# A change to a kernel

A Trainium2 kernel in Tile. Each change is traced through the code before it is run; then its result is given, and at the end why.

## The inputs

From the reference program:

~~~python
D_MODEL = 2048
BATCH = 1
SEQ = 128
DEPTH = 2
DEC_BATCH = 1
DEC_SEQ = 256
PAST_LEN = 128
GRID_W = 64
HEAD_DIM = 128
N_GROUPS = 4
GROUP_W = D_MODEL // N_GROUPS
GROUP_HEADS = GROUP_W // HEAD_DIM
NORM_EPS = 1e-6
NEG_INF = -1e30
LRU_W = GROUP_W
LRU_BLOCKS = GROUP_HEADS
LRU_BLOCK = LRU_W // LRU_BLOCKS
LRU_C = 8.0
CONV_W = 4
CONV_PAD = (1, 2)
NA_HEADS = GROUP_HEADS
NA_ROWS = 8
NA_COLS = 16
NA_QC = 16
NA_KC = 32
GQA_HEADS = GROUP_HEADS
GQA_KV_HEADS = 2
KV_W = GQA_KV_HEADS * HEAD_DIM
ROPE_THETA = 10000.0
Q_BLOCK = 128
ML_HEADS = GROUP_HEADS
ML_CHUNK = 64
IN_LAYOUT = (
    ('lru_x', LRU_W), ('lru_gate', LRU_W),
    ('na_q', GROUP_W), ('na_k', GROUP_W), ('na_v', GROUP_W), ('na_gate', GROUP_W),
    ('gqa_q', GROUP_W), ('gqa_k', KV_W), ('gqa_v', KV_W), ('gqa_gate', GROUP_W),
    ('ml_q', GROUP_W), ('ml_k', GROUP_W), ('ml_v', GROUP_W), ('ml_o', GROUP_W), ('ml_gate', GROUP_W),
    ('ml_if', 4 * ML_HEADS),
)
~~~

The reference program's inputs, by name, type and shape:

~~~text
x_prompt: float32 [1, 128, 2048]
x_sample: float32 [1, 256, 2048]
cache_na_k: float32 [1, 2, 128, 4, 128]
cache_na_v: float32 [1, 2, 128, 4, 128]
cache_gqa_k: float32 [1, 2, 128, 2, 128]
cache_gqa_v: float32 [1, 2, 128, 2, 128]
state_lru: float32 [1, 2, 2, 512]
state_mlstm_C: float32 [1, 2, 2, 4, 128, 128]
state_mlstm_n: float32 [1, 2, 2, 4, 128]
state_mlstm_m: float32 [1, 2, 2, 4]
c: float32 [1, 2048]
c_ctx: float32 [2048]
norm_w: float32 [2, 2048]
ada_w: float32 [2, 2048, 6144]
ada_b: float32 [2, 6144]
w_in: float32 [2, 2048, 7184]
lru_conv_w: float32 [2, 4, 512]
lru_conv_b: float32 [2, 512]
lru_wr: float32 [2, 2, 4, 128, 128]
lru_br: float32 [2, 2, 512]
lru_wi: float32 [2, 2, 4, 128, 128]
lru_bi: float32 [2, 2, 512]
lru_lambda: float32 [2, 2, 512]
na_rpb: float32 [2, 4, 15, 31]
gqa_qnorm: float32 [2, 128]
gqa_knorm: float32 [2, 128]
ml_gate_b: float32 [2, 16]
ml_out_norm: float32 [2, 512]
w_out: float32 [2, 2048, 2048]
final_norm_w: float32 [2048]
~~~

## The kernel

This version passes the check below. Parts that the changes do not touch are left out, as marked.

~~~python
from contextlib import ExitStack
import numpy as np
import concourse.bass as bass
import concourse.tile as tile
from concourse import mybir
from concourse._compat import with_exitstack
F32 = mybir.dt.float32
F32R = mybir.dt.float32r
AF = mybir.ActivationFunctionType
OP = mybir.AluOpType
AX = mybir.AxisListType
D = 2048
KC = D // 128
TP, TS = 128, 256
T = TP + TS
DEPTH = 2
TC_ARGS = dict(auto_bufs=True)
IN_DIM = 7184
EPS = 1e-6
# ... lines 20 to 22 left out
COL = dict(lru_x=0, lru_gate=512, na_q=1024, na_k=1536, na_v=2048, na_gate=2560, gqa_q=3072,
           gqa_k=3584, gqa_v=3840, gqa_gate=4096, ml_q=4608, ml_k=5120, ml_v=5632, ml_o=6144,
# ... lines 25 to 34 left out
for _name, _w in (("c", 32), ("norm", 32), ("fnorm", 16), ("ada_b", 96), ("conv_w", 32), ("conv_b", 8),
# ... lines 36 to 41 left out
def shape_consts():
    a = np.zeros((128, CC_W), np.float32)
    p = np.arange(128)
    def put(name, v):
        a[:, CC[name][0]:CC[name][1]] = v
    put("ident", np.eye(128))
# ... lines 48 to 50 left out
    put("mf", np.where(p[:, None] > p[None, :], BIG, 0.0))
    put("mb", np.where(p[:, None] < p[None, :], BIG, 0.0))
    qc, kc = p % 64, np.arange(64)
    st = np.clip(qc - 8, 0, 48)[:, None]
    put("nam", np.where((kc[None] >= st) & (kc[None] < st + 16), 0.0, NEG))
    inv = np.float32(10000.0) ** (-np.arange(32, dtype=np.float32) / np.float32(32))
    t = np.arange(256)
    ang = [(q.astype(np.float32)[:, None] * inv).astype(np.float32) for q in (t // 64, t % 64)]
    cos = np.concatenate([np.cos(ang[0]), np.cos(ang[0]), np.cos(ang[1]), np.cos(ang[1])], 1)
    sin = np.concatenate([-np.sin(ang[0]), np.sin(ang[0]), -np.sin(ang[1]), np.sin(ang[1])], 1)
    put("cos", cos.reshape(2, 128, 128).transpose(1, 0, 2).reshape(128, 256))
    put("sin", sin.reshape(2, 128, 128).transpose(1, 0, 2).reshape(128, 256))
    return a
@with_exitstack
def tile_hybrid_step(ctx: ExitStack, tc: tile.TileContext, I, O):
    nc = tc.nc
    ps_space = bass.MemoryType.PSUM
    consts = ctx.enter_context(tc.tile_pool(name="consts", bufs=1))
    big = ctx.enter_context(tc.tile_pool(name="big", bufs=1))
    wts = ctx.enter_context(tc.tile_pool(name="wts", bufs=1))
    lay = ctx.enter_context(tc.tile_pool(name="lay", bufs=1))
    wrk = ctx.enter_context(tc.tile_pool(name="wrk", bufs=1))
    pacc = ctx.enter_context(tc.tile_pool(name="pacc", bufs=1, space=ps_space))
    pscr = ctx.enter_context(tc.tile_pool(name="pscr", bufs=1, space=ps_space))
    pada = ctx.enter_context(tc.tile_pool(name="pada", bufs=1, space=ps_space))
# ... lines 76 to 87 stand in the diff
    WSW = 9999
    PRE = {0: True, 1: False}
    KG = {0: [2, 2, 2, 2, 4, 4], 1: [8, 8]}
    START = "PxPPxPPxPPxrPwwDDDD"
    clock = dict(now=0.0, due=0.0)
    deferred = []
    backlog = []
    def defer(dt, fn):
        deferred.append([clock["now"] + dt, fn])
    def run_deferred(force=False):
        while True:
# ... lines 99 to 105 left out
    def scr(name="s"):
        return pscr.tile([128, 512], F32, name=name, tag="s", bufs=2)
    def w(i, name):
        return wrk.tile([128, 512], F32, name=name, tag=f"w{i}", bufs=1)
    def sm(i, n, name):
        return wrk.tile([128, n], F32, name=name, tag=f"m{i}", bufs=2)
    cst = consts.tile([128, CC_W], F32, name="cst")
    prm = consts.tile([128, PP_W], F32, name="prm")
    nc.sync.dma_start(prm[:, :PP_1], I["prm"][:, :PP_1])
    def load_consts():
        nc.sync.dma_start(cst[:, CC["u"][0]:], I["cst"][:, CC["u"][0]:])
        nc.sync.dma_start(prm[:, PP_1:], I["prm"][:, PP_1:])
    def C(n):
        return cst[:, CC[n][0]:CC[n][1]]
    def P(n, l=None, parts=2):
        a, b = PP[n]
        if l is None:
            return prm[:, a:b]
        s = (b - a) // parts
        return prm[:, a + l * s:a + (l + 1) * s]
    ident = C("ident")
# ... lines 127 to 132 stand in the diff
    xl = [None] * KC
    mod = consts.tile([128, DEPTH, 48, 2], F32, name="mod")
    Amul = consts.tile([128, DEPTH, 16, 2], F32, name="Amul")
    lowest = consts.tile([128, 1], F32, name="lowest")
    nc.gpsimd.memset(lowest, -3.0e38)
    nabias = consts.tile([128, 640], F32, name="nabias")
    nc.gpsimd.memset(nabias, 0.0)
    SEG = ((0, TP), (TP, T))
    def act(out, in_, f, bias=0.0, scale=1.0, accum=None):
        if accum is None:
            return nc.scalar.activation(out, in_, f, bias=bias, scale=scale)
        return nc.scalar.activation(out, in_, f, bias=bias, scale=scale, accum_out=accum)
    def stt(out, a, s, b, op0, op1):
        return nc.vector.scalar_tensor_tensor(out, a, s, b, op0=op0, op1=op1)
    scond = consts.tile([128, 16, 2], F32, name="scond")
    cview = P("c").rearrange("p (k c) -> p k c", c=2)
    act(scond, cview, AF.Tanh, scale=0.5)
    stt(scond, scond, 1.0, cview, OP.add, OP.mult)
    nc.vector.tensor_scalar(scond, scond, 0.5, None, op0=OP.mult)
    def log_sigmoid(out, x, n, tagbase):
        t0 = sm(tagbase, n, "ls0")
        t1 = sm(tagbase + 1, n, "ls1")
        t2 = sm(tagbase + 2, n, "ls2")
        stt(t0, x, -1.0, x, OP.mult, OP.min)
        act(t0, t0, AF.Exp)
        nc.vector.tensor_scalar(t1, t0, 2.0, None, op0=OP.add)
# ... lines 159 to 162 left out
        for d in (13, 11, 9, 7, 5, 3):
            stt(t2, t2, 1.0 / d, t1, OP.add, OP.mult)
        stt(t2, t2, 1.0, t0, OP.add, OP.mult)
        nc.vector.tensor_scalar(t0, x, 0.0, None, op0=OP.min)
        stt(out, t2, -2.0, t0, OP.mult, OP.add)
# ... lines 168 to 174 left out
    def setup_params():
        log_sigmoid(ls4, P("lam"), 16, 0)
# ... lines 177 to 181 left out
    ada_acc = dict(done=0)
    last_ev = {}
    def order(later, earlier):
        tc.add_manual_dep(later, earlier.name,
                          mybir.DependencyInfo(mybir.DependencyClass.NoSync, mybir.DependencyReason.DATA),
                          reason="issue order")
    def traced(fn):
        bb = nc.cur_bb.bb
        n = len(bb.instructions)
        fn()
        return bb.instructions[n:]
    def critical(fn):
        for ins in traced(fn):
            if ins.engine == mybir.EngineType.DVE:
                last_ev["v"] = ins
# ... lines 197 to 221 left out
    def ada_pe(it):
        t = it["t"]
        raw = it["raw"]
        if t == 0:
            ada_acc["pe"] = scr("adap")
        ps = ada_acc["pe"]
        for kk in range(2):
            k = 2 * t + kk
            nc.tensor.matmul(ps[0:2, :], scond[:, k, :], raw[:, kk, :], start=k == 0, stop=k == KC - 1)
        if it["stop"]:
            row = w(0, "adarow")
            act(row[0:2, :], ps[0:2, :], AF.Copy)
            pt = scr("adat")
            for q in range(4):
                nc.tensor.transpose(pt[:, 2 * q:2 * q + 2], row[0:2, q * 128:(q + 1) * 128], ident[0:2, 0:2])
            for i, j0 in enumerate((0, 16)):
                nc.vector.tensor_copy(mod[:, 0, j0:j0 + 2, :], pt[:, 4 * i:4 * i + 4].rearrange("p (q c) -> p q c", c=2))
                ada_final_mod(0, j0, 2)
            ada_acc["done"] += 1
    def shifted(it, fn):
        p = tc.cur_priority
        tc.cur_priority = p + LOW
        fn()
        tc.cur_priority = p + (tc.cur_priority - p - LOW)
    def ada_dve(it):
        raw = it["raw"]
        def piece(c, o):
            it["left"] -= 1
            if it["start"] and c + o == 0:
                ada_acc["part"] = wrk.tile([128, 4, 2, D // OW], F32, name="part", tag="part", bufs=2)
            part = ada_acc["part"]
            jj = it["j"] - it["j0"]
            g = it["kb"] * NOP + o
            src = raw[:, o * OW:(o + 1) * OW]
            if c == 0:
                junk = wrk.tile([128, OW], mybir.dt.bfloat16, name="ajunk", tag="ajunk", bufs=1)
            else:
                junk = src
            d = nc.vector.scalar_tensor_tensor(junk, src, 1.0, sb(c, g * OW, OW),
                                           op0=OP.mult, op1=OP.mult, accum_out=part[:, jj, c, g:g + 1])
            if EVO and "v" in last_ev:
                order(d.ins, last_ev["v"])
            if it["stop"] and it["left"] == 0:
                l, j0, nj = it["l"], it["j0"], it["nj"]
                nc.vector.reduce_sum(mod[:, l, j0:j0 + nj, :], part[:, 0:nj], axis=AX.X)
                ada_final_mod(l, j0, nj)
                ada_acc["done"] += 1
        it["left"] = 2 * NOP
        for o in range(NOP):
            for c in range(2):
                backlog.append(lambda c=c, o=o: piece(c, o))
    rbc = wts.tile([128, T], F32, name="rbc")
    epsc = consts.tile([128, 1], F32, name="epsc")
# ... lines 275 to 281 stand in the diff
        else:
# ... lines 283 to 324 stand in the diff
        act(xh[k], cat[:, k, :], AF.Copy)
        nc.vector.tensor_sub(xl[k], cat[:, k, :], xh[k].bitcast(F32))
    S = {}
    HOLDS = dict(na_k="br_mlstm", na_v="br_lru", gqT="br_na")
    def six(name):
        while any(g.__name__ == HOLDS.get(name) for g in fillers):
            advance()
        return wts.tile([128, 1560], F32, name=name, tag="six", bufs=3)
    def cm(t):
# ... lines 334 to 341 left out
    def gate_in(chunk, ps):
        th = wrk.tile([128, T], F32, name="gth", tag="t15", bufs=3)
        act(th, ps[:, :T], AF.Tanh, scale=0.5)
        if chunk in cat_state:
            stt(th, th, 1.0, ps[:, :T], OP.add, OP.mult)
            stt(cat[:, chunk, :], th, 0.5, cat[:, chunk, :], OP.mult, OP.mult)
        else:
            stt(cat[:, chunk, :], th, 1.0, ps[:, :T], OP.add, OP.mult)
        mark(chunk)
    def branch_in(chunk, src):
        if chunk in cat_state:
            stt(cat[:, chunk, :], src, 0.5, cat[:, chunk, :], OP.mult, OP.mult)
        else:
            act(cat[:, chunk, :], src, AF.Copy)
        mark(chunk)
    def mark(chunk):
        cat_state[chunk] = cat_state.get(chunk, 0) + 1
    def lazy(key, view, alloc):
        def get():
            if key not in S:
                S[key] = alloc(key)
            return view(S[key])
        return get
    def copy_out(pairs, scale=1.0, done=None, n=4):
        def f(l, nb, ps, summed):
            for dst, src in pairs(nb, ps):
                if not summed:
                    nc.vector.tensor_add(dst, src, dst)
                    if scale != 1.0:
# ... lines 371 to 389 left out
        if nb in cat_state:
# ... lines 391 to 439 left out
    def load_lay():
        if lay_seq:
            src, n = lay_seq.pop(0)
# ... lines 443 to 451 left out
    def br_mlstm(l):
# ... lines 453 to 465 left out
        pb = scr("pb")
# ... lines 467 to 483 left out
        for h in range(4):
# ... lines 485 to 492 left out
            M = [wrk.tile([128, T], F32, name=f"M{d}", tag=f"M{d}", bufs=1) for d in range(2)]
# ... lines 494 to 508 left out
            for d in range(2):
                gp, g1, g2 = (g4[:, d, t, h:h + 1] for t in range(3))
                ml_ = M[d][:, 127:128] if d == 0 else M[d][:, 0:1]
                raw = M[d][:, 256:384] if d == 0 else M[d][:, 128:256]
# ... lines 513 to 515 left out
                for t, gt in enumerate((gp, g1, g2)):
                    ts = slice(t * 128, (t + 1) * 128)
# ... lines 518 to 556 left out
            def read_out(t):
                dn = den[:, t::3]
                ts = slice(t * 128, (t + 1) * 128)
# ... lines 560 to 590 left out
            for t in range(3):
                ts = slice(t * 128, (t + 1) * 128)
# ... lines 593 to 595 left out
            for t in range(3):
                ts = slice(t * 128, (t + 1) * 128)
# ... lines 598 to 607 left out
    def br_lru(l):
# ... lines 609 to 621 left out
        for g in range(4):
# ... lines 623 to 629 left out
            for d in range(2):
# ... lines 631 to 634 left out
                cs = slice(ci, ci + 1)
# ... lines 636 to 695 left out
    def br_na(l):
# ... lines 697 to 699 left out
        for h in range(4):
# ... lines 701 to 703 left out
            bias = nabias
            nc.gpsimd.tensor_tensor(bias[:, 128:512].rearrange("p (j c) -> p j c", j=6), rb,
                                    C("nam")[:, None, :].to_broadcast([128, 6, 64]), op=OP.add)
            s0, s1 = scr("s0"), scr("s1")
# ... lines 708 to 728 left out
    def br_gqa(l):
        gq = S["gqa_q"]
        kk = S["gqa_k"]
# ... lines 732 to 778 left out
        for h in range(4):
# ... lines 780 to 782 left out
            s0, s1 = scr("s0"), scr("s1")
            q0, q1 = qT[:, h, 128:256], qT[:, h, 256:384]
            nc.tensor.matmul(s0[:, 0:128], qT[:, h, 0:TP], kT[:, kv, 0:TP], start=True, stop=True)
            nc.tensor.matmul(s0[:, 128:384], q0, kT[:, kv, TP:T], start=True, stop=True)
            nc.tensor.matmul(s0[:, 384:512], q0, kvc[:, 0:128], start=True, stop=True)
            nc.tensor.matmul(s1[:, 0:128], q1, kvc[:, 0:128], start=True, stop=True)
            nc.tensor.matmul(s1[:, 128:384], q1, kT[:, kv, TP:T], start=True, stop=True)
            EP = wrk.tile([128, 128], F32, name="EP", tag="ktm", bufs=1)
            E0, E1 = w(0, "E0")[:, 0:384], w(1, "E1")[:, 0:384]
            nm, ssum = sm(5, 3, "nm"), sm(6, 3, "ssum")
            for i, (e, s) in enumerate(((EP, s0[:, 0:128]), (E0, s0[:, 128:512]), (E1, s1[:, 0:384]))):
                nc.vector.reduce_max(nm[:, i:i + 1], s, axis=AX.X, negate=True)
                act(e, s, AF.Exp, bias=nm[:, i:i + 1], accum=ssum[:, i:i + 1])
            vs = slice(kv * 128, (kv + 1) * 128)
            yield from attn_tail(8 + h, (EP, E0, E1), ssum, 256, 0, 0, 128,
                                 gv[:, 0, vs], (gv[:, 1, vs], gv[:, 2, vs]), kvc[:, 128:256])
    fillers = []
    def start(fn):
        return lambda l: fillers.append(fn(l))
    gk_get = lazy("gqa_k", lambda t: t, lambda key: wts.tile([128, 3, 256], F32, name="gqa_k", tag="gqa_k", bufs=1))
    def cm_group(name, get, scale=1.0):
        pairs = lambda nb, ps: [(get()[:, nb, :], ps[:, :T])]
        return ("cm", [(name, 512)], pairs, copy_out(pairs, scale))
    def tm_group(cols, pairs, done=None):
        return ("tm", cols, pairs, copy_out(pairs, 1.0, done, 3))
    def lru_pairs(nb, ps):
        return [(lru_get()[:, nb, 1:129], ps[:, 0:TP]), (lru_get()[:, nb, 132:388], ps[:, TP:T])]
    G = {
        "vif": tm_group([("gqa_v", 256), ("ml_if", 16)],
# ... lines 812 to 817 left out
        "lru_x": ("cm", [("lru_x", 512)], lru_pairs, copy_out(lru_pairs, 1.0, start(br_lru))),
        "na_q": cm_group("na_q", lazy("na_q", cm, six), SC),
        "na_k": cm_group("na_k", lazy("na_k", cm, six)),
        "na_v": tm_group([("na_v", 512)], lambda nb, ps: [(nav_get()[:, nb, :], ps)], start(br_na)),
        "gqa_q": tm_group([("gqa_q", 512)], lambda nb, ps: [(gq_get()[:, nb, :], ps)], start(br_gqa)),
        "gqa_k": tm_group([("gqa_k", 256)], lambda nb, ps: [(gk_get()[:, nb, :], ps[:, 0:256])]),
        "ml_o": ("cm", [("ml_o", 512)], lambda nb, ps: [(cat[:, 12 + nb, :], ps[:, :T])], mlo),
        "ml_gate": ("cm", [("ml_gate", 512)], None, mlgate),
        "lru_gate": ("cm", [("lru_gate", 512)], lambda nb, ps: [(cat[:, nb, :], ps[:, :T])], lrugate),
        "na_gate": ("cm", [("na_gate", 512)], None, gate_evac(4)),
        "gqa_gate": ("cm", [("gqa_gate", 512)], None, gate_evac(8)),
    }
    xold = {}
# ... lines 831 to 849 stand in the diff
    EARLY = {0: ["vif", "ml_q", "ml_k", "ml_o", "lru_gate", "ml_v", "lru_x", "na_q", "gqa_k"],
             1: ["vif", "ml_q", "ml_k", "ml_o", "lru_gate", "ml_v", "lru_x", "na_q", "gqa_k"]}
    LATE = {0: ["ml_gate", "na_k", "na_v", "gqa_q", "na_gate", "gqa_gate"],
            1: ["ml_gate", "na_k", "na_v", "gqa_q", "na_gate", "gqa_gate"]}
    def visit(l, name, k0, k1):
# ... lines 855 to 867 stand in the diff
    def ada_ss(l, k0, k1):
        out = []
        while k0 < k1:
            n = min(4, k1 - k0)
            out.append([ada(l, base + k0, n) for base in (0, 16)])
            k0 += n
        return out
    def seq(groups):
        return [it for g in groups for r in g for it in r]
    def gate(l):
        return [it for i in range(4) for it in ada(l, 32 + 4 * i, 4)]
    def merge(main, side):
        out, n, m = [], len(main), len(side)
        j = 0
        for i, it in enumerate(main):
            out.append(it)
            while j < m and j * n < (i + 1) * m:
                out.append(side[j])
                j += 1
        return out + side[j:]
    def kbounds(l):
        b = [0]
        for n in KG[l]:
            b.append(b[-1] + n)
        return b
    def mod_item(l, k0, k1):
        return dict(type="mod", l=l, ks=range(k0, k1), first=k0 == 0)
    plan = []
    for l in range(DEPTH):
        kb = kbounds(l)
        if l == 0:
            first = [dict(type="a", t=t, mode="pe", stop=t == 7) for t in range(8)]
            plan += first
        plan.append(mod_item(l, 0, kb[1]))
        main, side, due = [], [], []
        for i in range(len(KG[l])):
            if i:
                side += seq(ada_ss(l, kb[i], kb[i + 1])) + [mod_item(l, kb[i], kb[i + 1])]
                due.append((len(main) - LAG, len(side)))
            main += visits(l, EARLY[l], kb[i], kb[i + 1])
        m = o = 0
        while o < len(side):
            while due and m >= due[0][0]:
                plan += side[o:due[0][1]]
                o = max(o, due.pop(0)[1])
            n = min(len(side), max(o, int(RATE[l] * (m + 1))))
            plan += side[o:n]
            o = n
            plan.append(main[m])
            m += 1
        main = main[m:] + visits(l, LATE[l], 0, KC) + [dict(type="split", l=l)] + out_items(l)
# ... lines 919 to 962 stand in the diff
            if len(ring_items) > NADA:
                while ring_items[-NADA - 1].get("left", 0) > 0:
# ... lines 965 to 977 stand in the diff
    def advance():
        try:
            clock["due"] = clock["now"] + next(fillers[0])
        except StopIteration:
            fillers.pop(0)
    def drain_backlog(n=None):
        while backlog and n != 0:
            backlog.pop(0)()
            n = None if n is None else n - 1
    mods = []
    def need(l, k):
        while (l, k) not in ready:
            m = mods[0]
            while ada_acc["done"] < m[0]:
                if backlog:
                    drain_backlog(1)
                else:
                    run_deferred(True)
            mods.pop(0)
            modulate(m[1], m[2])
            ready.add((m[1], m[2]))
    ready = set()
    def tick(dt):
        clock["now"] += dt
        drain_backlog(max(1, (len(backlog) + 7) // 8))
        run_deferred()
        if mods and ada_acc["done"] >= mods[0][0]:
            need(*mods[0][1:])
        while fillers and clock["due"] <= clock["now"]:
            advance()
    accs = {}
    accb = [pacc.tile([128, 512], F32, name=f"acc{nb}") for nb in range(4)]
# ... lines 1010 to 1018 stand in the diff
            it["ev"](it["l"], nb, ps, summed)
        else:
            for dst, src in it["pairs"](nb, ps):
                if summed:
                    act(dst, src, AF.Copy)
                else:
                    nc.vector.tensor_add(dst, src, dst)
    def block(it, nb):
        kind = it["kind"]
        n = it["n"]
        h, lo = it["h"], it["lo"]
        if it["start"]:
            accs[nb] = accb[nb]
            if not it["first"] and pre(it, nb):
# ... lines 1033 to 1042 stand in the diff
                out = ps[:, 0:T]
            else:
                ts = slice(nb * 128, (nb + 1) * 128)
                trip = ((xl[k][:, ts], h[:, kk, 0:n]), (xh[k][:, ts], h[:, kk, 0:n]),
                        (xh[k][:, ts], lo[:, kk, 0:n]))
                out = ps[:, 0:n]
            for i, (a, b) in enumerate(trip):
                nc.tensor.matmul(out, a, b, start=s0 and i == 0, stop=s1 and i == 2,
# ... lines 1051 to 1057 stand in the diff
    n_first = sum(1 for it in plan[:plan.index(next(p for p in plan if p["type"] == "mod"))])
    pos = dict(w=0, a=0, s=0)
    ring_items = []
    def upto(key, lst, fn, n):
        while pos[key] < min(n, len(lst)):
            fn(lst[pos[key]])
            pos[key] += 1
    nc.scalar.dma_start(cst[:, 0:CC["u"][0]], I["cst"][:, 0:CC["u"][0]])
    act(warm, scond[:, 0, 0:1], AF.Sqrt, bias=epsc, scale=0.0)
    spread_scond()
    pos["a"] = n_first
    xq = [range(k, k + 4) for k in range(0, KC, 4)]
    for tok in START:
        if tok == "x":
            for k in xq[0]:
                nc.sync.dma_start(xr[k], I["xT"][:, k, :])
            for k in xq.pop(0):
                square_in(k, xr[k], nc.gpsimd)
        elif tok == "w":
            upto("w", wl, w_dma, pos["w"] + 1)
        elif tok == "r":
            rstd_bc()
        elif tok == "P":
            it = first.pop(0)
            a_dma(it)
            ada_pe(it)
        elif tok == "D":
            it = a_items[pos["a"]]
            upto("a", a_items, a_dma, pos["a"] + 1)
            ada_dve(it)
            it["early"] = True
            drain_backlog()
    cur_w = 0
    held = []
    open_banks = False
    opened = [False] * DEPTH
    for it in plan:
        ty = it["type"]
        if ty == "a" and (it["i"] < n_first or it.get("early")):
            continue
        if ty == "a":
            upto("a", a_items, a_dma, it["i"] + NADA - 1)
# ... lines 1100 to 1109 stand in the diff
                    load_consts()
                for k in it["ks"]:
                    need(l, k)
                if l == 0:
                    defer(60.0, setup_params)
        elif ty == "split":
            while fillers:
                advance()
            for k in KORDER_OUT:
                split_cat(k)
            cat_state.clear()
            S.clear()
            for n4 in range(3):
                load_old(it["l"], n4)
        else:
            cur_w = it["i"]
            for k in it["ks"]:
                if it["src"] == "w_in":
                    need(it["l"], k)
            if it["start"] and not it["first"] and it["src"] == "w_in" and not opened[it["l"]]:
                opened[it["l"]] = open_banks = True
            if open_banks and PRE[it["l"]] and not it["first"]:
                open_banks = False
                for nb in PREB:
                    t = accb[nb]
# ... lines 1135 to 1142 stand in the diff
                held = []
# ... lines 1144 to 1160 stand in the diff
    assert f["x_prompt"].shape == (1, TP, D) and f["x_sample"].shape == (1, TS, D)
# ... lines 1162 to 1167 stand in the diff
        a[n] = f[n]
    p = np.zeros((128, PP_W), np.float32)
    def put(name, v):
        v = np.asarray(v)
        w_ = PP[name][1] - PP[name][0]
        p[:, PP[name][0]:PP[name][1]] = np.broadcast_to(v.reshape(v.shape[0], -1), (128, w_))
    def ch(v):
        v = v.reshape(*v.shape[:-1], v.shape[-1] // 128, 128)
        return np.moveaxis(v, -1, 0)
    cc = np.stack([f["c_ctx"], f["c"][0]], 0)
    put("c", ch(cc).transpose(0, 2, 1))
    put("norm", ch(f["norm_w"]))
    put("fnorm", ch(f["final_norm_w"][None]))
# ... lines 1181 to 1188 left out
    put("qn", f["gqa_qnorm"].reshape(1, -1))
    put("kn", f["gqa_knorm"].reshape(1, -1))
    put("gb", f["ml_gate_b"].reshape(1, -1))
    put("m0", f["state_mlstm_m"][0].reshape(1, -1))
    a["prm"] = p
    a["cst"] = shape_consts()
    def kv(k, v):
        return np.concatenate([k[0].transpose(0, 2, 3, 1), v[0].transpose(0, 2, 1, 3)], -1)
    a["gqc"] = kv(f["cache_gqa_k"], f["cache_gqa_v"])
    pq = np.arange(128)
    j = np.arange(-2, 4)
    row = j[None, :, None] - (pq // 64)[:, None, None] + 7
    colx = np.clip(np.arange(64)[None, None, :] - (pq % 64)[:, None, None] + 15, 0, 30)
    nab = f["na_rpb"][:, :, row, colx].reshape(2, 4, 128, 384)
    a["nac"] = np.concatenate([kv(f["cache_na_k"], f["cache_na_v"]), nab], -1)
    c = f["state_mlstm_C"][0]
    n = f["state_mlstm_n"][0]
    cn = np.concatenate([c, n[..., None]], -1)
    a["mlc"] = cn.transpose(0, 2, 3, 1, 4).reshape(2, 4, 128, 258)
    lw = np.stack([f["lru_wr"], f["lru_wi"]], 2)
    a["lw"] = lw.transpose(0, 3, 4, 1, 2, 5).reshape(2, 4, 128, 512)
    return {k: np.ascontiguousarray(v) for k, v in a.items()}
def kernel(**inputs):
    import concourse.bacc as bacc
    from concourse.bass_utils import run_bass_kernel_spmd
    nc = bacc.Bacc("TRN2", target_bir_lowering=False, num_devices=1)
    arrays = {f"in_{k}": v for k, v in lay_out(inputs).items()}
    I = {k[3:]: nc.dram_tensor(k, v.shape, mybir.dt.from_np(v.dtype), kind="ExternalInput").ap()
         for k, v in arrays.items()}
    O = {k: nc.dram_tensor(f"out_{k}", s, F32, kind="ExternalOutput").ap() for k, s in OUT_SHAPES.items()}
    with tile.TileContext(nc, **TC_ARGS) as tc:
# ... lines 1220 to 1226 stand in the diff
        o["na_k"].transpose(0, 3, 2, 1)[None],
        o["na_v"].reshape(1, 2, TP, 4, 128),
        o["gqa_k"].reshape(1, 2, TP, 2, 128),
        o["gqa_v"].reshape(1, 2, TP, 2, 128),
        o["lru"].transpose(0, 2, 3, 1).reshape(1, 2, 2, 512),
        mlc[None, ..., :128],
        mlc[None, ..., 128],
        o["mm"].reshape(1, 2, 2, 4),
    )
    return tuple(np.ascontiguousarray(v) for v in res)
~~~

## The check

Each version is built for the chip and then run in the instruction-level simulator with its race detector on. The run must end, and the outputs must be finite and agree with the reference within bounds. A version can fail by a data race, a semaphore race, a deadlock, NaN or inf, wrong values, a read of memory that it has not written, or a refusal by the build. The simulator fills memory that was never written with NaN and refuses most reads of bytes that still belong to an earlier tile. Tile gives a tile its slot at its first write; tiles of one tag take their slots in the order in which the code first writes them, while other ready work may be reordered; a deadlock over slots is found when the kernel is built.

## Change 1, to the kernel above

~~~diff
--- before.py
+++ after.py
@@ -76,12 +76,12 @@
     LAG = 3
     RATE = {0: 3.0, 1: 2.0}
     NRAW, NADA = 3, 4
-    THR = False
     EVO = True
     PREB = (0, 1, 2)
     KW = 512
     OW = 512
-    PAIR = ""
+    TAILN = 8
+    SPREAD_AT, NPART = 2, 2
     LOW = 0
     NKB = D // KW
     NOP = KW // OW
@@ -127,6 +127,8 @@
     ones = C("ones")
     cat = big.tile([128, 16, T], F32, name="cat")
     X = cat
+    tail_st = {}
+    xtmd = tc.dram_tile([128, 3, 256], F32, name="xtmd")
     xdram = tc.dram_tile([128, KC, T], F32, name="xdram")
     xh = [big.tile([128, T], F32R, name=f"xh{k}") for k in range(KC)]
     xr = [big.tile([128, T], F32, name=f"xr{k}", tag=f"xl{k}", bufs=1) for k in range(KC)]
@@ -275,7 +277,7 @@
     nc.gpsimd.memset(epsc, EPS)
     warm = consts.tile([128, 1], F32, name="warm")
     sqlast = {}
-    def square_in(k, x, eng=nc.vector):
+    def square_in(k, x, eng=nc.vector, last=KC - 1):
         if k == 0:
             sqlast["acc"] = w(5, "sqacc")[:, 0:T]
             act(sqlast["acc"], x, AF.Square)
@@ -283,42 +285,62 @@
             sqacc = sqlast["acc"]
             s = wrk.tile([128, T], F32, name="sq", tag="t15", bufs=3)
             act(s, x, AF.Square)
-            if k < KC - 1:
+            if k < last:
                 eng.tensor_tensor(sqacc, sqacc, s, op=OP.add)
             sqlast["t"] = s
-    def rstd_bc():
+    def rms_sum():
         ps = scr("rms")
         for i, src in enumerate((sqlast["acc"], sqlast["t"])):
             for t in range(3):
                 nc.tensor.matmul(ps[:, t:t + 1], src[:, t * 128:(t + 1) * 128], ones[:, 0:1],
                                  start=i == 0 and t == 0, stop=i == 1, skip_group_check=True)
-        r = sm(0, 3, "rstd")
-        v = sm(1, 3, "msq")
-        t = sm(2, 3, "rnewt")
-        act(r, ps[:, 0:3], AF.Sqrt, bias=epsc, scale=1.0 / D)
-        nc.vector.tensor_scalar(v, ps[:, 0:3], 1.0 / D, EPS, op0=OP.mult, op1=OP.add)
+        return ps[:, 0:3]
+    def rms_newton(r, v, t):
         nc.vector.reciprocal(r, r)
         nc.vector.tensor_mul(t, r, r)
         stt(t, t, -0.5, v, OP.mult, OP.mult)
         stt(r, t, 1.5, r, OP.add, OP.mult)
+    def rms_spread(r, blocks):
         pb = scr("rbcp")
-        for i in range(3):
-            nc.tensor.transpose(pb[:, i * 128:(i + 1) * 128], r[:, i:i + 1].to_broadcast([128, 128]), ident)
-        act(rbc, pb[:, :T], AF.Copy)
+        for i, t in enumerate(blocks):
+            nc.tensor.transpose(pb[:, t * 128:(t + 1) * 128], r[:, i:i + 1].to_broadcast([128, 128]), ident)
+        cs = slice(blocks[0] * 128, blocks[-1] * 128 + 128)
+        act(rbc[:, cs], pb[:, cs], AF.Copy)
         return pb
-    def modulate(l, k):
-        if l > 0 and k >= KG[l][0]:
+    def rstd_bc():
+        ps = rms_sum()
+        r = sm(0, 3, "rstd")
+        v = sm(1, 3, "msq")
+        act(r, ps, AF.Sqrt, bias=epsc, scale=1.0 / D)
+        nc.vector.tensor_scalar(v, ps, 1.0 / D, EPS, op0=OP.mult, op1=OP.add)
+        rms_newton(r, v, sm(2, 3, "rnewt"))
+        rms_spread(r, (0, 1, 2))
+    def from_tm(k):
+        ps = scr("xcm")
+        for t in range(3):
+            nc.tensor.transpose(ps[:, t * 128:(t + 1) * 128], xr[k][:, t * 128:(t + 1) * 128], ident)
+        return ps
+    def modulate(l, k, segs=((0, 0, TP), (1, TP, T))):
+        if l == 0:
+            x = xr[k]
+        elif k < KG[1][0]:
+            x = X[:, k, :]
+        else:
             xr[k] = big.tile([128, T], F32, name=f"xr{k}", tag=f"xl{k}", bufs=1)
-            nc.sync.dma_start(xr[k], xdram[:, k, :])
-        x = xr[k] if l == 0 or k >= KG[l][0] else X[:, k, :]
+            if k < 14:
+                nc.sync.dma_start(xr[k], xdram[:, k, :])
+                x = xr[k]
+            else:
+                nc.sync.dma_start(xr[k].rearrange("p (t n) -> p t n", t=3), xtmd[:, :, (k - 14) * 128:(k - 13) * 128])
+                x = from_tm(k)
         t = wrk.tile([128, T], F32, name="xmt", tag="t15", bufs=3)
-        for c, (a, b) in enumerate(SEG):
+        for c, a, b in segs:
             stt(t[:, a:b], x[:, a:b], Amul[:, l, k, c:c + 1], rbc[:, a:b], OP.mult, OP.mult)
-        for c, (a, b) in enumerate(SEG):
+        for c, a, b in segs:
             act(xh[k][:, a:b], t[:, a:b], AF.Identity, bias=mod[:, l, k, c:c + 1])
-        if l == 0 or k >= KG[l][0]:
+        if l == 0 or KG[1][0] <= k:
             xl[k] = big.tile([128, T], F32R, name=f"xl{k}", tag=f"xl{k}", bufs=1)
-        for c, (a, b) in enumerate(SEG):
+        for c, a, b in segs:
             stt(xl[k][:, a:b], t[:, a:b], mod[:, l, k, c:c + 1], xh[k].bitcast(F32)[:, a:b],
                 OP.add, OP.subtract)
     def split_cat(k):
@@ -831,19 +853,27 @@
     def load_old(l, n4):
         xold[n4] = cm(six("xold"))
         src = I["xT"] if l == 0 else xdram
-        nc.sync.dma_start(xold[n4], src[:, 4 * n4:4 * n4 + 4, :])
-    def out_evac(l, n4):
+        n = 4 if n4 < 3 else 2
+        nc.sync.dma_start(xold[n4][:, 0:n, :], src[:, 4 * n4:4 * n4 + n, :])
+        if n4 == 3:
+            tail_st["x"] = xold[3].rearrange("p b t -> p (b t)")[:, 2 * T:4 * T].rearrange("p (t n) -> p t n", t=3)
+            nc.sync.dma_start(tail_st["x"], I["xtm"] if l == 0 else xtmd)
+    def out_evac(l, n0):
         def f(_l, nb, ps, summed):
-            n = 4 * n4 + nb
+            n = n0 + nb
             for c, (a, b) in enumerate(SEG):
-                stt(X[:, n, a:b], ps[:, a:b], mod[:, l, 32 + n, c:c + 1], xold[n4][:, nb, a:b],
+                stt(X[:, n, a:b], ps[:, a:b], mod[:, l, 32 + n, c:c + 1], xold[n // 4][:, n % 4, a:b],
                     OP.mult, OP.add)
-            square_in(n, X[:, n, :])
-            if l == 0:
+            square_in(n, X[:, n, :], last=13)
+            if l == 0 and n >= KG[1][0]:
                 nc.scalar.dma_start(xdram[:, n, :], X[:, n, :])
+            elif l == 0 and n == 7:
+                nc.scalar.dma_start(xdram[:, 0:8, :], X[:, 0:8, :])
+            if l + 1 == DEPTH:
+                act(X[:, n, :], X[:, n, :], AF.Copy, scale=P("fnorm")[:, n:n + 1])
             if n == 8:
                 act(warm, sqlast["acc"][:, 0:1], AF.Sqrt)
-            if nb == 3 and n4 == 0:
+            if n == 3:
                 load_old(l, 3)
         return f
     KORDER_OUT = [12, 13, 14, 15, 0, 1, 2, 3, 4, 5, 6, 7, 8, 9, 10, 11]
@@ -855,13 +885,18 @@
         kind, cols, pairs, ev = G[name]
         return [dict(type="w", l=l, kind=kind, cols=[(COL[n], wd) for n, wd in cols], ev=ev, pairs=pairs,
                      ks=(2 * t, 2 * t + 1), src="w_in", name=name, start=2 * t == k0,
-                     stop=2 * t + 2 == k1, first=k0 == 0, last=k1 == KC) for t in range(k0 // 2, k1 // 2)]
+                     stop=2 * t + 2 == k1, first=k0 == 0, last=k1 == KC, tail=False) for t in range(k0 // 2, k1 // 2)]
     def visits(l, names, k0, k1):
         return [it for n in names for it in visit(l, n, k0, k1)]
     def out_items(l):
-        return [dict(type="w", l=l, kind="cm", cols=[(n4 * 512, 512)], ev=out_evac(l, n4),
-                     pairs=None, ks=(KORDER_OUT[2 * t], KORDER_OUT[2 * t + 1]), src="w_out", name="out", start=t == 0,
-                     stop=t == 7, first=True, last=True) for n4 in range(4) for t in range(8)]
+        def item(kind, c0, wd, ev, ks, t, nt, tail):
+            return dict(type="w", l=l, kind=kind, cols=[(c0, wd)], ev=ev, pairs=None, ks=ks, src="w_out",
+                        name="out", start=t == 0, stop=t == nt - 1, first=True, last=True, tail=tail, t=t)
+        out = [item("cm", 512 * n4, 512, out_evac(l, 4 * n4), KORDER_OUT[2 * t:2 * t + 2], t, 8, False)
+               for n4 in range(3) for t in range(8)]
+        out += [item("cm", 1536, 256, out_evac(l, 12), KORDER_OUT[4 * t:4 * t + 4], t, 4, False) for t in range(4)]
+        out += [item("tm", 1792, 256, None, KORDER_OUT[4 * t:4 * t + 4], t, 4, True) for t in range(4)]
+        return out
     def ada(l, j0, nj):
         return [dict(type="a", l=l, j0=j0, nj=nj, j=j, kb=kb, mode="dve", start=j == j0 and kb == 0,
                      stop=j == j0 + nj - 1 and kb == NKB - 1) for j in range(j0, j0 + nj) for kb in range(NKB)]
@@ -919,44 +954,42 @@
         side = gate(l)
         if l + 1 < DEPTH:
             side += seq(ada_ss(l + 1, 0, KG[l + 1][0]))
-        plan += merge(main[:-4], side) + main[-4:]
+        plan += merge(main[:-TAILN], side) + main[-TAILN:]
     n = 0
+    mods_req = {}
     for it in plan:
         if it["type"] == "a" and it["stop"]:
             n += 1
         elif it["type"] == "mod":
             it["req"] = n
+            for k in it["ks"]:
+                mods_req[it["l"], k] = n
     wl = [it for it in plan if it["type"] == "w"]
-    for i, it in enumerate(wl):
-        nxt = wl[i + 1] if i + 1 < len(wl) else None
-        it["hold"] = not it["stop"] and ((it["start"] and "s" in PAIR) or (nxt["stop"] and "e" in PAIR))
-        if it["start"]:
-            run = 0
-        if run % 2 == 0 and "a" in PAIR and not it["stop"]:
-            it["hold"] = True
-        run += 1
+    NB_ORDER = dict(tm=(1, 2, 0), cm=(0, 1, 2, 3))
+    NB_STD = dict(tm=(0, 1, 2), cm=(0, 1, 2, 3))
     for i, it in enumerate(wl):
         it["i"] = i
         it["n"] = sum(c[1] for c in it["cols"])
-    last_dma = {}
+        it["hold"] = it["l"] == 1 and it["name"] == "vif" and it["first"] and it["ks"][0] % 4 == 0
+        it["order"] = NB_ORDER[it["kind"]] if it["name"] == "vif" and it["l"] == 1 and it["first"] else NB_STD[it["kind"]]
+    def kview(t, it):
+        nk = len(it["ks"])
+        return t[:, 0:nk * it["n"]].rearrange("p (k n) -> p k n", k=nk)
     def w_dma(it):
-        raw = wts.tile([128, 2, 512], F32, name="raw", tag="raw", bufs=NRAW)
+        ks = it["ks"]
+        raw = kview(wts.tile([128, 1024], F32, name="raw", tag="raw", bufs=NRAW), it)
         it["raw"] = raw
         o = 0
         for c0, wd in it["cols"]:
-            ks = it["ks"]
-            src = I[it["src"]][it["l"], ks[0] * 128:ks[0] * 128 + 256, c0:c0 + wd]
-            last_dma["w"] = nc.sync.dma_start(raw[:, :, o:o + wd], src.rearrange("(k p) n -> p k n", p=128))
+            src = I[it["src"]][it["l"], ks[0] * 128:(ks[-1] + 1) * 128, c0:c0 + wd]
+            nc.sync.dma_start(raw[:, :, o:o + wd], src.rearrange("(k p) n -> p k n", p=128))
             o += wd
     def w_split(it):
-        n = it["n"]
         raw = it["raw"]
-        h = wts.tile([128, 2, 512], F32R, name="wh", tag="wh", bufs=4)
-        it["h"] = h
-        it["lo"] = wts.tile([128, 2, 512], F32R, name="wl", tag="wl", bufs=4)
-        act(h[:, :, 0:n], raw[:, :, 0:n], AF.Copy)
-        eng = nc.vector if it["i"] % 2 and it["i"] > WSW else nc.gpsimd
-        eng.tensor_tensor(it["lo"][:, :, 0:n], raw[:, :, 0:n], h.bitcast(F32)[:, :, 0:n], op=OP.subtract)
+        it["h"] = kview(wts.tile([128, 1024], F32R, name="wh", tag="wh", bufs=4), it)
+        it["lo"] = kview(wts.tile([128, 1024], F32R, name="wl", tag="wl", bufs=4), it)
+        act(it["h"], raw, AF.Copy)
+        nc.gpsimd.tensor_tensor(it["lo"], raw, it["h"].bitcast(F32), op=OP.subtract)
     def a_dma(it):
         if it["mode"] == "dve":
             ring_items.append(it)
@@ -965,13 +998,11 @@
                     drain_backlog(1)
             it["raw"] = wts.tile([128, KW], F32, name="araw", tag="adar", bufs=NADA)
             r0 = it["j"] * 128
-            d = nc.sync.dma_start(it["raw"], I["ada_t"][it["l"], r0:r0 + 128, it["kb"] * KW:(it["kb"] + 1) * KW])
-            if THR and "w" in last_dma:
-                order(d.ins, last_dma["w"].ins)
+            nc.sync.dma_start(it["raw"], I["ada_t"][it["l"], r0:r0 + 128, it["kb"] * KW:(it["kb"] + 1) * KW])
             return
         t = it["t"]
         if t < 3:
-            it["raw"] = wts.tile([128, 2, 512], F32, name="araw", tag="raw", bufs=NRAW)
+            it["raw"] = wts.tile([128, 1024], F32, name="araw", tag="raw", bufs=NRAW).rearrange("p (k n) -> p k n", k=2)
         else:
             it["raw"] = six("araw")[:, 0:1024].rearrange("p (k n) -> p k n", k=2)
         nc.sync.dma_start(it["raw"], I["ada_p"][t * 256:t * 256 + 256, :].rearrange("(k p) n -> p k n", p=128))
@@ -1010,9 +1041,10 @@
     def pre(it, nb):
         return PRE[it["l"]] and nb in PREB
     def consume(its):
-        for nb in range(4 if its[0]["kind"] == "cm" else 3):
-            for it in its:
-                block(it, nb)
+        for nb in its[0]["order"]:
+            if nb * 128 < its[0]["n"] or its[0]["kind"] == "tm":
+                for it in its:
+                    block(it, nb)
     def drain_bank(it, nb, ps):
         summed = it["first"] or pre(it, nb)
         if it["last"]:
@@ -1033,10 +1065,10 @@
                 for dst, src in it["pairs"](nb, accs[nb]):
                     act(src, dst, AF.Copy)
         ps = accs[nb]
-        for kk in range(2):
-            k = it["ks"][kk]
+        nk = len(it["ks"])
+        for kk, k in enumerate(it["ks"]):
             s0 = it["start"] and kk == 0 and (it["first"] or not pre(it, nb))
-            s1 = it["stop"] and kk == 1
+            s1 = it["stop"] and kk == nk - 1
             if kind == "cm":
                 cs = slice(nb * 128, (nb + 1) * 128)
                 trip = ((h[:, kk, cs], xh[k]), (h[:, kk, cs], xl[k]), (lo[:, kk, cs], xh[k]))
@@ -1051,7 +1083,109 @@
                                  skip_group_check=not it["first"])
         if it["stop"]:
             critical(lambda: drain_bank(it, nb, ps))
-        tick(6 * (T if kind == "cm" else n) / 2400.0)
+        tick(3 * nk * (T if kind == "cm" else n) / 2400.0)
+    tail_items = []
+    def spread_gate(l):
+        gate_ = w(3, "gatetm").rearrange("p (c n) -> p c n", c=2)
+        ps = scr("gatep")
+        for c in range(2):
+            for q in range(2):
+                o = c * 256 + q * 128
+                nc.tensor.transpose(ps[:, o:o + 128], mod[:, l, 46 + q, c:c + 1].to_broadcast([128, 128]), ident)
+        act(gate_, ps.rearrange("p (c n) -> p c n", c=2), AF.Copy)
+        fn = None
+        if l + 1 == DEPTH:
+            fn = w(4, "fntm")[:, 0:256]
+            ps = scr("fnp")
+            for q in range(2):
+                nc.tensor.transpose(ps[:, q * 128:(q + 1) * 128],
+                                    P("fnorm")[:, 14 + q:15 + q].to_broadcast([128, 128]), ident)
+            act(fn, ps[:, 0:256], AF.Copy)
+        return gate_, fn
+    def tail(it):
+        l = it["l"]
+        bank = {1: accb[2], 2: accb[3], 0: accb[0]}
+        if not tail_items:
+            tail_st["gate"], tail_st["fn"] = spread_gate(l)
+        tail_items.append(it)
+        def mm(jt, t):
+            ts = slice(t * 128, (t + 1) * 128)
+            nk = len(jt["ks"])
+            for kk, k in enumerate(jt["ks"]):
+                h, lo = jt["h"][:, kk, :], jt["lo"][:, kk, :]
+                for i, (u, v) in enumerate(((xl[k], h), (xh[k], h), (xh[k], lo))):
+                    nc.tensor.matmul(bank[t][:, 0:256], u[:, ts], v, start=jt["start"] and kk + i == 0,
+                                     stop=jt["stop"] and kk == nk - 1 and i == 2)
+            tick(3 * nk * 256 / 2400.0)
+        base = tail_st.get("base")
+        def evac(t):
+            c = min(t, 1)
+            x = tail_st["x"][:, t, :]
+            u = wrk.tile([128, 256], F32, name="utm", tag="utm", bufs=1)
+            nc.vector.tensor_tensor(u, bank[t][:, 0:256], tail_st["gate"][:, c, :], op=OP.mult)
+            nc.vector.tensor_tensor(x, x, u, op=OP.add)
+        def root(t):
+            q = sm(0, 1, "qtm")
+            sq = wrk.tile([128, 256], F32, name="sqtm", tag="t15", bufs=3)
+            act(sq, tail_st["x"][:, t, :], AF.Square, accum=q)
+            r = sm(1, 1, "rtm")
+            v = sm(2, 1, "vtm")
+            act(r, q, AF.Sqrt, bias=base[:, t:t + 1], scale=1.0 / D)
+            nc.vector.tensor_scalar(v, q, 1.0 / D, base[:, t:t + 1], op0=OP.mult, op1=OP.add)
+            rms_newton(r, v, sm(9, 1, "ttm"))
+            return r
+        mm(it, 1)
+        if it["t"] == 1:
+            ps = rms_sum()
+            tail_st["base"] = wrk.tile([128, 3], F32, name="base", tag="base", bufs=1)
+            nc.vector.tensor_scalar(tail_st["base"], ps, 1.0 / D, EPS, op0=OP.mult, op1=OP.add)
+        if not it["stop"]:
+            return
+        after = tail_next if l == 0 else tail_out
+        critical(lambda: evac(1))
+        for t, prev in ((2, 1), (0, 2)):
+            r = root(prev)
+            for j, jt in enumerate(tail_items):
+                mm(jt, t)
+                if t == 0:
+                    upto("s", wl, w_split, it["i"] + 2 + j)
+                if j == SPREAD_AT:
+                    pb = rms_spread(r, (prev,))
+                    todo = after(prev, r, pb)
+                    for _ in range(NPART):
+                        next(todo)
+            critical(lambda: evac(t))
+            for ins in traced(lambda: [None for _ in todo]):
+                if ins.engine == mybir.EngineType.DVE:
+                    order(ins, last_ev["v"])
+        r = root(0)
+        pb = rms_spread(r, (0,))
+        for _ in after(0, r, pb):
+            pass
+        tail_items.clear()
+        if l == 0:
+            nc.scalar.dma_start(xtmd, tail_st["x"])
+    def tail_next(t, r, pb):
+        for k in range(KG[1][0]):
+            while ada_acc["done"] < mods_req[1, k]:
+                drain_backlog(1)
+            modulate(1, k, ((min(t, 1), t * 128, t * 128 + 128),))
+            if t == 0:
+                ready.add((1, k))
+            yield
+    def tail_out(t, r, pb):
+        ts = slice(t * 128, (t + 1) * 128)
+        yt_ = w(t, "ytm")[:, 0:256]
+        stt(yt_, tail_st["x"][:, t, :], r, tail_st["fn"], OP.mult, OP.mult)
+        nc.scalar.dma_start(O["ytm"][t], yt_)
+        yield
+        for g, (k0, k1) in enumerate(((0, 4), (4, 8), (8, 11), (11, 14))):
+            y = wrk.tile([128, 4, 128], F32, name="yt", tag=f"yt{g}", bufs=1)[:, 0:k1 - k0, :]
+            src = pb if g == 0 else rbc
+            (nc.gpsimd if g == 2 else nc.vector).tensor_tensor(
+                y, X[:, k0:k1, ts], src[:, None, ts].to_broadcast([128, k1 - k0, 128]), op=OP.mult)
+            (nc.sync if g % 2 else nc.scalar).dma_start(O["yT"][:, k0:k1, ts], y)
+            yield
     a_items = [it for it in plan if it["type"] == "a"]
     for i, it in enumerate(a_items):
         it["i"] = i
@@ -1100,10 +1234,8 @@
             (ada_pe if it["mode"] == "pe" else ada_dve)(it)
         elif ty == "mod":
             l = it["l"]
-            mods.extend((it["req"], l, k) for k in it["ks"])
+            mods.extend((it["req"], l, k) for k in it["ks"] if (l, k) not in ready)
             if it["first"]:
-                if l > 0:
-                    rstd_bc()
                 upto("w", wl, w_dma, cur_w + 4)
                 if l == 0:
                     upto("a", a_items, a_dma, n_first + NADA - 1)
@@ -1135,8 +1267,13 @@
                     nc.tensor.matmul(t, xh[0][:, 0:128], xh[0][:, 0:1].to_broadcast([128, 512]),
                                      start=True, stop=True)
             upto("w", wl, w_dma, cur_w + 4)
-            upto("s", wl, w_split, cur_w + 3)
+            upto("s", wl, w_split, min(cur_w + 3, next((jt["i"] + 1 for jt in wl[cur_w:cur_w + 4]
+                                                        if jt["tail"] and jt["stop"]), len(wl))))
             upto("w", wl, w_dma, cur_w + 6)
+            if it["tail"]:
+                tail(it)
+                cur_w += 1
+                continue
             held.append(it)
             if not it["hold"]:
                 consume(held)
@@ -1144,17 +1281,7 @@
             cur_w += 1
     drain_backlog()
     run_deferred(True)
-    pb = rstd_bc()
-    for k in range(KC):
-        yt = w(k % 6, "yt")[:, 0:T]
-        if k % 3 == 2:
-            xf = wrk.tile([128, T], F32, name="xf", tag="t15", bufs=3)
-            act(xf, X[:, k, :], AF.Copy, scale=P("fnorm")[:, k:k + 1])
-            nc.gpsimd.tensor_tensor(yt, xf, rbc, op=OP.mult)
-        else:
-            stt(yt, X[:, k, :], P("fnorm")[:, k:k + 1], pb[:, 0:T] if k < 2 else rbc, OP.mult, OP.mult)
-        (nc.sync if k % 2 else nc.scalar).dma_start(O["yT"][:, k, :], yt)
-OUT_SHAPES = dict(yT=(128, 16, T), na_k=(2, 128, 4, 128), na_v=(2, 128, 512), gqa_k=(2, 128, 256),
+OUT_SHAPES = dict(yT=(128, 14, T), ytm=(3, 128, 256), na_k=(2, 128, 4, 128), na_v=(2, 128, 512), gqa_k=(2, 128, 256),
                   gqa_v=(2, 128, 256), lru=(2, 128, 2, 4), mlc=(2, 4, 128, 258), mm=(2, 8))
 def lay_out(inp):
     f = {k: np.asarray(v) for k, v in inp.items()}
@@ -1162,6 +1289,7 @@
     a = {}
     x = np.concatenate([f["x_prompt"][0], f["x_sample"][0]], 0)
     a["xT"] = x.T.reshape(KC, 128, T).transpose(1, 0, 2)
+    a["xtm"] = x[:, 14 * 128:].reshape(3, 128, 256).transpose(1, 0, 2)
     a["ada_t"] = f["ada_w"].transpose(0, 2, 1)
     a["ada_p"] = np.concatenate([f["ada_w"][0, :, 0:256], f["ada_w"][0, :, 2048:2304]], 1)
     for n in ("w_in", "w_out"):
@@ -1220,7 +1348,7 @@
         tile_hybrid_step(tc, I, O)
     r = run_bass_kernel_spmd(nc, [arrays], core_ids=[0]).results[0]
     o = {k: np.asarray(r[f"out_{k}"]) for k in OUT_SHAPES}
-    y = o["yT"].transpose(1, 0, 2).reshape(D, T).T
+    y = np.concatenate([o["yT"].transpose(1, 0, 2).reshape(14 * 128, T).T, o["ytm"].reshape(T, 256)], 1)
     mlc = o["mlc"].reshape(2, 4, 128, 2, 129).transpose(0, 3, 1, 2, 4)
     res = (
         y[None, :TP], y[None, TP:],
~~~

### Trace

1. Hunks in order.
   - Flags: THR and PAIR go; TAILN=8, SPREAD_AT=2 and NPART=2 come.
   - DRAM tile `xtmd` [128,3,256].
   - `square_in` gains `last`; `rstd_bc` splits into `rms_sum`, `rms_newton`, `rms_spread`.
   - `modulate` takes segments, and k 14 and 15 of layer 1 come through `from_tm`.
   - `load_old` and `out_evac`: chunks 12 and 13 only, token-major tail in the spare half of `xold[3]`, fewer xdram writes, fnorm scaling in place.
   - `out_items`: 24 cm items of 512, 4 cm of 256, 4 tail.
   - `hold` and `order` for layer 1's first vif; `kview` on raw, wh, wl.
   - `consume` and `block`: variable nk and bank order.
   - `tail`, `tail_next`, `tail_out`: banks accb[2], accb[3], accb[0]; tags utm, base, yt0..3, m9.
   - Main loop: split clamp, tail call, final loop removed. Host arrays and output shapes follow.

2. Does every xdram chunk read have a writer? KG[1][0] is 8. Layer 0 writes `xdram[:, 0:8, :]` at n==7 and one chunk each for n=8..13. Layer 1 reads 0:4, 4:8, 8:12, then 12:14 because `n = 4 if n4 < 3 else 2`. `modulate` reads xdram only for `k < 14`. Chunks 14 and 15 come from `xtmd`, written by `nc.scalar.dma_start(xtmd, tail_st["x"])` before layer 1's second mod item. All bytes have writers, and these are tiles whose dependencies Tile tracks.

3. Does the tail fit in `xold[3]`? Columns 2T..4T are 768..1536, so 768 words = 3*256, inside 1560. The two DMAs fill 0..768 and 768..1536. The body of `cm` is left out; a four-block view is what the use `[:, 4 blocks, T]` needs. Tag six has three slots: xold[0..2] fill them at split, and xold[3] is first written at n==3, after the last read of xold[0] in that same evacuation. No later six allocation precedes the end of the tail, as the branches were all advanced at split.

4. Are the kview shapes right? vif has n=272 and nk=2: 544 columns. The 256-wide items have nk=4: 1024. The ks slices of KORDER_OUT are 12–15, 0–3, 4–7, 8–11, so `ks[0] * 128:(ks[-1] + 1) * 128` is 512 contiguous rows. The matmul takes lhsT [128,128] and rhs [128,256], giving 256 fp32 columns, inside the one-bank limit of the Trainium skill's PSUM page.

5. Can wh and wl deadlock? The tail revisits all four items, occupying all four slots. With last tail item i, the clamp at i-1 and i gives min(..., i+1): no split of i+1 beforehand. In the t==0 pass, `mm(jt, t)` precedes `upto("s", wl, w_split, it["i"] + 2 + j)`: j=0 splits i+1 into the slot freed by tail item 0; j=3 splits i+4. Each slot's last reader is already written.
   Raw has three slots, while `cur_w + 6` requests up to i+5. Raw i+1..i+3 take slots freed by splits i-2..i; raw i+4 waits for split i+1, which needs only raw i+1 and tail item 0's last matmul. Neither needs raw i+4, so there is no cycle.

6. And the held pair? Layer 1 vif items have ks[0]=0,2,4,6; hold at 0 and 4. When the second of a pair arrives, wh holds at most cur-1..cur+2: four. Order (1,2,0) covers all three banks. Since `last` is false on k 0..8, `drain_bank` takes the pairs path, so no completion callback depends on nb order.

7. Does `while ada_acc["done"] < mods_req[1, k]: drain_backlog(1)` spin? The side list goes into `merge(main[:-TAILN], side)`, so every layer 1 scale and shift item for k<8 precedes the last eight main items. Their pieces are in backlog, and done reaches the request before backlog empties.
   Is the gate ready for n=12? The last side item can leave a couple of pieces; six block ticks pass before bank 0's evacuation, each draining at least one. `spread_gate`, reading mod 46 and 47, comes later still.

8. Does early modulation overwrite operands still needed? The order is t=1, 2, 0. In the t=2 pass `todo` rewrites xh[k] and xl[k], k<8, columns 128..256 only: NPART=2 of them among the mm(·,2), the rest after `evac(2)`. mm(·,2) reads 256..384, and all mm(·,1) are already written. In the t=0 pass, block 2 is rewritten in the same way; block 0 is rewritten after every mm. Columns are disjoint, or the reader is earlier in code and tracked. For k<8 no new xl tile is made, so the old one stays valid. `ready` is set only at t==0.

9. Is the normalisation complete? `last=13` leaves square 13 in `sqlast["t"]`, and acc sums 0..12. `rms_sum` adds both. Base is sum/D+EPS, and `root` adds q/D for the 256 tail channels: all 2048 channels. No other t15 tile is allocated between the square of 13 and `rms_sum`. In `rms_sum`, the first matmul's start clears bits for the bank, and later columns overwrite then add, as the PSUM page says of first_mm. `base` is fetched again on entry for the stop item, so it holds this layer's tile.

10. `rms_spread(r, (prev,))` puts r column 0 into block prev of pb and rbc; later reads use exactly that block. In `tail_out` g==0 reads pb on VectorE, one PSUM input, and g==2 on GpSimd reads rbc in SBUF, not PSUM. `from_tm` feeds stt with one PSUM tensor. ScalarE and VectorE sharing pb's bank is serialised by the framework.

11. Output: X is squared before `act(X, X, Copy, scale=fnorm)`, then multiplied by rbc: X·w·r. Groups 0–4, 4–8, 8–11, 11–14 cover 14 chunks. ytm is x·r·fn, with fn spread from fnorm 14 and 15. The host joins 1792 and 256 columns. `xtm` is token-major with the same block order; gate index c=min(t,1) matches the prompt block and both sample blocks.

12. The bank groups: accb[2] opens at tail item 0 and stops at item 3; accb[3] and accb[0] open later in full. The 256-wide cm item used only accb[0] and accb[1], finished before. The manual orders point from later DVE instructions to the earlier evac, so no reversed edge arises.

13. Space: utm 1 KiB, yt0..3 8 KiB, and small tiles; the total cannot be formed from the printed lines.

14. Weighing: nothing printed fails. The riskiest new access is the block-wise rewrite of xh and xl under the running tail matmuls; `segs` of one 128-column block closes it. What remains is unseen space and slot pressure. The forecast is a pass.

Verdict before the run: it passes the check (chance of passing: 82 in 100).

### Result

The version passed the check.

## Why change 1 passed

A near version read memory that it had not written, or went out of bounds:

~~~text
RuntimeError: Attempt to read data for sbuf tensor mod_119 (id: 41) accessed memory that's uninitialized
~~~

From that version to this one:

~~~diff
--- before.py
+++ after.py
@@ -81,5 +81,5 @@
     KW = 512
     OW = 512
-    TAILN = 4
+    TAILN = 8
     SPREAD_AT, NPART = 2, 2
     LOW = 0
@@ -870,4 +870,6 @@
             elif l == 0 and n == 7:
                 nc.scalar.dma_start(xdram[:, 0:8, :], X[:, 0:8, :])
+            if l + 1 == DEPTH:
+                act(X[:, n, :], X[:, n, :], AF.Copy, scale=P("fnorm")[:, n:n + 1])
             if n == 8:
                 act(warm, sqlast["acc"][:, 0:1], AF.Sqrt)
@@ -1154,6 +1156,7 @@
                         next(todo)
             critical(lambda: evac(t))
-            for _ in todo:
-                pass
+            for ins in traced(lambda: [None for _ in todo]):
+                if ins.engine == mybir.EngineType.DVE:
+                    order(ins, last_ev["v"])
         r = root(0)
         pb = rms_spread(r, (0,))
@@ -1178,14 +1181,9 @@
         yield
         for g, (k0, k1) in enumerate(((0, 4), (4, 8), (8, 11), (11, 14))):
-            y = wrk.tile([128, 4, 128], F32, name="yt", tag=f"yt{g}", bufs=1)
-            for k in range(k0, k1):
-                if k % 3 == 2:
-                    xf = wrk.tile([128, 128], F32, name="xf", tag="t15", bufs=3)
-                    act(xf, X[:, k, ts], AF.Copy, scale=P("fnorm")[:, k:k + 1])
-                    nc.gpsimd.tensor_tensor(y[:, k - k0, :], xf, rbc[:, ts], op=OP.mult)
-                else:
-                    src = pb if k == 0 else rbc
-                    stt(y[:, k - k0, :], X[:, k, ts], P("fnorm")[:, k:k + 1], src[:, ts], OP.mult, OP.mult)
-            (nc.sync if g % 2 else nc.scalar).dma_start(O["yT"][:, k0:k1, ts], y[:, 0:k1 - k0, :])
+            y = wrk.tile([128, 4, 128], F32, name="yt", tag=f"yt{g}", bufs=1)[:, 0:k1 - k0, :]
+            src = pb if g == 0 else rbc
+            (nc.gpsimd if g == 2 else nc.vector).tensor_tensor(
+                y, X[:, k0:k1, ts], src[:, None, ts].to_broadcast([128, k1 - k0, 128]), op=OP.mult)
+            (nc.sync if g % 2 else nc.scalar).dma_start(O["yT"][:, k0:k1, ts], y)
             yield
     a_items = [it for it in plan if it["type"] == "a"]
@@ -1237,5 +1235,5 @@
         elif ty == "mod":
             l = it["l"]
-            mods.extend((it["req"], l, k) for k in it["ks"])
+            mods.extend((it["req"], l, k) for k in it["ks"] if (l, k) not in ready)
             if it["first"]:
                 upto("w", wl, w_dma, cur_w + 4)
~~~

The easiest place to break is the residual gate of output chunks 12 and 13 in layer 1. `out_evac` reads `mod[:, l, 32 + n, c:c + 1]`, columns 44 and 45. Those columns are written only when the last `gate(l)` group, 44 to 47, runs its final piece: `nc.vector.reduce_sum(mod[:, l, j0:j0 + nj, :], ...)`. In layer 1 the side list is `gate(l)` alone, 64 items, so this group ends the merge.

`TAILN = 8` keeps all eight 256-wide items out of the merge. Recounted from the plan, 112 main items remain and the last side item lands before the last 512-wide item. Its two pieces then have ten block ticks, each draining at least one, before chunk 12 is evacuated.

With `TAILN = 4` the merge takes 116 main items, and the last side item lands directly before the stop item of the 256-wide group. In `block` the evacuation, `critical(lambda: drain_bank(it, nb, ps))`, precedes `tick`, so the read is issued before its writer exists. The message names `mod_119`, uninitialized; that the columns are 44 and 45 is likely, since it prints none. The rule is from code and message: Tile orders a read only after writes already issued.

On a chip. No chip run of this version is shown, and a pass in the simulator leaves that open.

The trace in hindsight. The forecast was right. Step 7 decided it: it asked "Is the gate ready for n=12?" and closed on the eight unmerged items and the ticks before bank 0's evacuation. Its "six block ticks" counts only the three 256-wide items before the stop item. In layer 1 the last side item also precedes the last 512-wide item, adding four ticks, so the true count is ten; the conclusion stands. Step 3 rested partly on the left-out body of `cm`, and step 13 left the space total open; the pass settles that the build found room and that the simulator met no deadlock.

To carry over. When work is interleaved by a merge that stops a fixed number of items before the end, place the last producer by the merge arithmetic and count the drains before its first reader, in the layer whose side list ends with that producer.
